# HGRN2 fast path: one mid-chunk reference for each 128-token chunk, rescaled running state, and a wider fallback test

A Trainium2 kernel in Tile, reviewed for correctness before it was run.

## The reference

~~~python
import math
import jax, jax.numpy as jnp
from jax import lax
import numpy as np
D_MODEL = 1024
BATCH = 1
SEQ = 1024
DEPTH = 1
DEC_BATCH = 8
DEC_SEQ = 4
PAST_LEN = 8192
PAGE_SIZE = 128
MIX_WIDTH = D_MODEL
A_WIDTH = MIX_WIDTH // 2
B_WIDTH = MIX_WIDTH - A_WIDTH
A_HEAD_DIM = 128
A_KEY_DIM = 128
A_HEADS = A_WIDTH // A_HEAD_DIM
A_QK = A_HEADS * A_KEY_DIM
CONV_WIDTH = 31
CHUNK = 64
EPS = 1e-6
IN_WIDTH = A_QK + A_QK + A_WIDTH + A_WIDTH + 2 * B_WIDTH + B_WIDTH
kernel_name = "hymba_hgrn2_conformer_conv_step"
def rmsnorm(x, g):
    xf = x.astype(jnp.float32)
    y = xf * lax.rsqrt(jnp.mean(xf * xf, axis=-1, keepdims=True) + EPS)
    return (y * g.astype(jnp.float32)).astype(x.dtype)
def layernorm(x, g, b):
    xf = x.astype(jnp.float32)
    mu = jnp.mean(xf, axis=-1, keepdims=True)
    var = jnp.mean(jnp.square(xf - mu), axis=-1, keepdims=True)
    y = (xf - mu) * lax.rsqrt(var + EPS)
    return (y * g.astype(jnp.float32) + b.astype(jnp.float32)).astype(x.dtype)
def hgrn2_chunked(q, k, v, logf, s0):
    n, t, h, dk = q.shape
    dv = v.shape[-1]
    c = math.gcd(t, CHUNK)
    nc = t // c
    def to_chunks(a):
        return a.astype(jnp.float32).reshape(n, nc, c, h, a.shape[-1]).transpose(1, 0, 3, 2, 4)
    qc, kc, vc, gc = to_chunks(q), to_chunks(k), to_chunks(v), to_chunks(logf)
    causal = jnp.tril(jnp.ones((c, c), dtype=bool))[:, :, None]
    def step(s, inp):
        qb, kb, vb, gb = inp
        g = jnp.cumsum(gb, axis=2)
        diff = g[:, :, :, None, :] - g[:, :, None, :, :]
        decay = jnp.exp(jnp.where(causal, diff, -jnp.inf))
        scores = jnp.einsum('nhtd,nhsd,nhtsd->nhts', qb, kb, decay)
        o = (jnp.einsum('nhts,nhsv->nhtv', scores, vb)
             + jnp.einsum('nhtd,nhdv->nhtv', qb * jnp.exp(g), s))
        g_last = g[:, :, -1:, :]
        s_new = (jnp.exp(g_last[:, :, 0, :])[..., None] * s
                 + jnp.einsum('nhsd,nhsv->nhdv', kb * jnp.exp(g_last - g), vb))
        return s_new, o
    s_fin, oc = lax.scan(step, s0.astype(jnp.float32), (qc, kc, vc, gc))
    o = oc.transpose(1, 0, 3, 2, 4).reshape(n, t, h, dv)
    return o, s_fin
def causal_dwconv(u, buf, w, b):
    full = jnp.concatenate([buf.astype(u.dtype), u], axis=1)
    y = lax.conv_general_dilated(full, w.astype(u.dtype)[:, None, :], (1,), 'VALID',
                                 dimension_numbers=('NWC', 'WIO', 'NWC'),
                                 feature_group_count=u.shape[-1])
    return y + b.astype(u.dtype), full[:, -(CONV_WIDTH - 1):]
def mixer_layer(x, s0, conv_buf, norm_g, w_in, lb, a_norm_g, b_glu, conv_w, conv_b, ln_g, ln_b, w_out):
    n, t, _ = x.shape
    h = rmsnorm(x, norm_g)
    proj = h @ w_in.astype(h.dtype)
    s1 = A_QK
    s2 = s1 + A_QK
    s3 = s2 + A_WIDTH
    s4 = s3 + A_WIDTH
    s5 = s4 + 2 * B_WIDTH
    q, fp, i, za, glu, zb = jnp.split(proj, [s1, s2, s3, s4, s5], axis=-1)
    q = jax.nn.silu(q)
    lbf = lb.astype(jnp.float32)
    f = lbf + (1.0 - lbf) * jax.nn.sigmoid(fp.astype(jnp.float32))
    k = 1.0 - f
    logf = jnp.log(f)
    heads = lambda a, d: a.reshape(n, t, A_HEADS, d)
    o_a, s_new = hgrn2_chunked(heads(q, A_KEY_DIM), heads(k, A_KEY_DIM),
                               heads(i, A_HEAD_DIM), heads(logf, A_KEY_DIM), s0)
    o_a = rmsnorm(o_a, a_norm_g).astype(x.dtype).reshape(n, t, A_WIDTH) * jax.nn.silu(za)
    glu = glu + b_glu.astype(glu.dtype)
    u = glu[..., :B_WIDTH] * jax.nn.sigmoid(glu[..., B_WIDTH:])
    cv, buf_new = causal_dwconv(u, conv_buf, conv_w, conv_b)
    o_b = jax.nn.silu(layernorm(cv, ln_g, ln_b)) * jax.nn.silu(zb)
    out = jnp.concatenate([o_a, o_b], axis=-1) @ w_out.astype(x.dtype)
    return x + out, s_new, buf_new
def setup_inputs(seed: int = 0) -> dict:
    key = jax.random.key(seed)
    ks = jax.random.split(key, 16)
    f32 = jnp.float32
    return {
        "x_prompt": jax.random.normal(ks[0], (BATCH, SEQ, D_MODEL), f32),
        "x_sample": jax.random.normal(ks[1], (DEC_BATCH, DEC_SEQ, D_MODEL), f32),
        "state_hgrn": 0.5 * jax.random.normal(ks[2], (DEPTH, DEC_BATCH, A_HEADS, A_KEY_DIM, A_HEAD_DIM), f32),
        "state_conv": 0.5 * jax.random.normal(ks[3], (DEPTH, DEC_BATCH, CONV_WIDTH - 1, B_WIDTH), f32),
        "norm_in_g": 1.0 + 0.05 * jax.random.normal(ks[4], (DEPTH, D_MODEL), f32),
        "w_in": jax.random.normal(ks[5], (DEPTH, D_MODEL, IN_WIDTH), f32) * D_MODEL ** -0.5,
        "lb_logits": 0.5 * jax.random.normal(ks[6], (DEPTH + 1, A_QK), f32),
        "hgrn_norm_g": 1.0 + 0.05 * jax.random.normal(ks[7], (DEPTH, A_HEAD_DIM), f32),
        "b_glu": 0.02 * jax.random.normal(ks[8], (DEPTH, 2 * B_WIDTH), f32),
        "conv_w": jax.random.normal(ks[9], (DEPTH, CONV_WIDTH, B_WIDTH), f32) * CONV_WIDTH ** -0.5,
        "conv_b": 0.02 * jax.random.normal(ks[10], (DEPTH, B_WIDTH), f32),
        "ln_g": 1.0 + 0.05 * jax.random.normal(ks[11], (DEPTH, B_WIDTH), f32),
        "ln_b": 0.02 * jax.random.normal(ks[12], (DEPTH, B_WIDTH), f32),
        "w_out": jax.random.normal(ks[13], (DEPTH, MIX_WIDTH, D_MODEL), f32) * MIX_WIDTH ** -0.5,
        "final_norm_g": 1.0 + 0.05 * jax.random.normal(ks[14], (D_MODEL,), f32),
    }
def reference(x_prompt, x_sample, state_hgrn, state_conv, norm_in_g, w_in, lb_logits, hgrn_norm_g,
              b_glu, conv_w, conv_b, ln_g, ln_b, w_out, final_norm_g):
    lb_all = jnp.cumsum(jax.nn.softmax(lb_logits.astype(jnp.float32), axis=0), axis=0)
    hp, hs = x_prompt, x_sample
    sp_list, cp_list, ss_list, cs_list = [], [], [], []
    for l in range(DEPTH):
        lw = (norm_in_g[l], w_in[l], lb_all[l], hgrn_norm_g[l], b_glu[l], conv_w[l], conv_b[l],
              ln_g[l], ln_b[l], w_out[l])
        s0p = jnp.zeros((hp.shape[0], A_HEADS, A_KEY_DIM, A_HEAD_DIM), jnp.float32)
        c0p = jnp.zeros((hp.shape[0], CONV_WIDTH - 1, B_WIDTH), hp.dtype)
        hp, sp, cp = mixer_layer(hp, s0p, c0p, *lw)
        hs, ss, cs = mixer_layer(hs, state_hgrn[l], state_conv[l], *lw)
        sp_list.append(sp)
        cp_list.append(cp)
        ss_list.append(ss)
        cs_list.append(cs)
    y_prompt = rmsnorm(hp, final_norm_g)
    y_sample = rmsnorm(hs, final_norm_g)
    new_state_hgrn_prompt = jnp.stack(sp_list)
    new_state_conv_prompt = jnp.stack(cp_list)
    new_state_hgrn_sample = jnp.stack(ss_list)
    new_state_conv_sample = jnp.stack(cs_list)
    return (y_prompt, y_sample, new_state_hgrn_prompt, new_state_conv_prompt, new_state_hgrn_sample, new_state_conv_sample)
_drawn_inputs = setup_inputs
def setup_inputs(seed=0):
    import zlib
    import numpy as np
    out = dict(_drawn_inputs(seed))
    spreads = {}
    factors = {'hgrn_norm_g': 2.821, 'b_glu': 2.808, 'conv_b': 5.86, 'ln_g': 4.094, 'ln_b': 8.0}
    for name, (base, spread) in spreads.items():
        noise = np.random.default_rng([zlib.crc32(name.encode()), seed]).standard_normal(out[name].shape)
        drawn = base * np.exp(spread * noise) if base else spread * noise
        out[name] = __import__('jax').numpy.asarray(drawn.astype(out[name].dtype))
    for name, factor in factors.items():
        out[name] = (out[name] * factor).astype(out[name].dtype)
    return out
~~~

## The kernel before

This version passed the check below.

Parts that the change does not touch are left out, as marked.

~~~python
import math
from contextlib import ExitStack
from functools import partial
import concourse.bass as bass
import concourse.tile as tile
from concourse import mybir
from concourse.masks import make_identity
F32 = mybir.dt.float32
BF16 = mybir.dt.bfloat16
F32R = mybir.dt.float32r
U8 = mybir.dt.uint8
I32 = mybir.dt.int32
AF = mybir.ActivationFunctionType
ALU = mybir.AluOpType
AX = mybir.AxisListType
P = 128
D = 1024
SEQ = 1024
NB = 8
NS = 4
ST = NB * NS
TOK = SEQ + ST
MB = 352
KO = 8
H = 4
CW = 31
PAD = CW - 1
UW = PAD + SEQ
UEND = UW + NB * (PAD + NS)
EPS = 1e-6
LB_MIN = 0.02
VPOS = 4
LEAD = 10.0
HU = 3
NWARM = 12
X1 = 2
LHP = 2000
HP = 3000
BQ, BF, BI, BZA, BGA, BGB, BZB = 0, 4, 8, 12, 16, 20, 24
C_HG = 0
C_BGLU = 1
C_CW = 9
C_CB = C_CW + 4 * CW
C_LNG = C_CB + 4
C_LNB = C_LNG + 4
C_LOG = C_LNB + 4
C_END = C_LOG + 8
LEVELS = (64, 32, 16, 8, 4, 2, 1)
NMASK = 2 + len(LEVELS)
class Clock:
    def __init__(self, eng, cost):
        self.eng, self.cost, self.ns = eng, cost, 0.0
    def __getattr__(self, name):
        f = getattr(self.eng, name)
        def g(*a, **k):
            self.ns += self.cost(name, a, k)
            return f(*a, **k)
        return g
def _free(ap):
    n = 1
    for d in ap.shape[1:]:
        n *= d
    return n
def _dve_ns(name, a, k):
    n = _free(a[0])
    return 90 + n / 0.96 * (2 if "scan" in name else 1)
def _pe_ns(name, a, k):
    rhs = k.get("rhs")
    n = _free(a[0])
    if rhs is None:
        return 109
    return max(107, n / 2.4) if rhs.dtype == F32R else max(60, 4 * n / 2.4)
def emit(nc, tc, h, fast, flag_out=None):
    HW = 6 if fast else 5
    with ExitStack() as ctx:
        pool = ctx.enter_context(tc.tile_pool(name="sb%d" % fast, bufs=1))
        psp = ctx.enter_context(
            tc.tile_pool(name="ps%d" % fast, bufs=1, space=bass.MemoryType.PSUM)
        )
        def sb(shape, tag, bufs=1, dt=F32):
            return pool.tile(shape, dt, tag=tag, name=tag, bufs=bufs)
        def big(dt=F32, w=TOK):
            return pool.tile([P, 4, w], dt, tag="big", name="big", bufs=6)
        def bank(tag, bufs):
            return psp.tile([P, 512], F32, tag=tag, name=tag, bufs=bufs)
        def mmbank():
            return bank("mm", 4)
        def aux():
            return bank("aux", 2)
        S = nc.scalar
        V, T = Clock(nc.vector, _dve_ns), Clock(nc.tensor, _pe_ns)
        ident = sb([P, P], "ident")
        make_identity(nc, ident)
        eps = sb([P, 1], "eps")
        nc.vector.memset(eps, EPS)
        avgr = sb([P, P], "avg", dt=F32R)
        avg = avgr.bitcast(F32)
        av = sb([P, P], "st", 5)
        nc.vector.memset(av, 1.0 / P)
        nc.vector.tensor_copy(avgr, av)
# ... lines 101 to 103 left out
        gin = sb([P, D], "u", 2)
        vt = sb([P, 8, 512], "vt")
        vs = sb([P, P], "vs")
        xsT = sb([P, KO, ST], "ho", 2)
        X = {"raw": 1, "u": 2, "wh": 2, "qkg": 5}
        XTAG = ("raw", "u", "wh", "wh", "raw", "qkg", "u", "wh", "qkg")
        def load_x(tb):
            n = P if tb < 8 else ST
            xr = sb([P, D], XTAG[tb], X[XTAG[tb]])
            src = h["xp"][tb * P : (tb + 1) * P, :] if tb < 8 else h["xs"]
            nc.sync.dma_start(xr[0:n, :], src)
            return xr, n
        def prep_x(tb, xr, n):
            sq = sb([P, 1], "ss", 4)
            junk = sb([P, D], "hw", HW, BF16)
            S.activation(junk[0:n, :], xr[0:n, :], AF.Square, accum_out=sq[0:n, :])
            S.activation(sq[0:n, :], sq[0:n, :], AF.Ln, bias=eps[0:n, :], scale=1.0 / D)
            S.activation(sq[0:n, :], sq[0:n, :], AF.Exp, scale=-0.5)
            V.scalar_tensor_tensor(
                xr[0:n, :], xr[0:n, :], sq[0:n, :], gin[0:n, :], ALU.mult, ALU.mult
            )
            for hf in range(2):
                tp = aux() if hf else mmbank()
                for k in range(4):
                    ko = hf * 4 + k
                    T.transpose(
                        tp[:, k * n : (k + 1) * n],
                        xr[0:n, ko * P : (ko + 1) * P],
                        ident[0:n, 0:n],
                    )
                src = tp[:, 0 : 4 * n].rearrange("p (k t) -> p k t", t=n)
                hi = xT[0][hf][:, :, tb * P : tb * P + n]
                S.copy(hi, src)
                if tb == 8:
                    S.copy(xsT[:, 4 * hf : 4 * hf + 4, :], src)
                V.tensor_tensor(
                    xT[1][hf][:, :, tb * P : tb * P + n], src, hi.bitcast(F32), ALU.subtract
                )
        def v_block(tb):
# ... lines 143 to 180 left out
        for j in range(4):
            dst = wih[:, 2 * j : 2 * j + 2, :]
            S.copy(dst, wrs[j])
            wil.append(sb([P, 2, 512], "qkg", 5, F32R))
            V.tensor_tensor(wil[j], wrs[j], dst.bitcast(F32), ALU.subtract)
            if j == X1:
                prep_x(1, *xs[1])
        prep_x(8, *xs[8])
        vps = mmbank()
        for j in range(4):
            for k in range(2):
# ... lines 192 to 199 left out
                )
        S.copy(vs, vps[:, 0:P])
        for tb in range(2, 8):
            prep_x(tb, *load_x(tb))
        cols = sb([P, C_END], "cols")
        nc.sync.dma_start(cols, h["cols"])
        nmask = 1 if fast else NMASK
        masks = sb([P, nmask, P], "masks", dt=U8)
        smask = sb([P, nmask, ST], "smask", dt=U8)
        for m0 in range(0, nmask, 5):
            m1 = min(nmask, m0 + 5)
            mr = sb([P, 5, P], "raw", 1, I32)
            nc.sync.dma_start(mr[:, 0 : m1 - m0, :], h["masks"][:, m0:m1, :])
# ... lines 213 to 231 left out
        nc.sync.dma_start(bones, h["bones"])
        ptss = sb([P, ST], "pts")
        nc.gpsimd.memset(ptss, 0.0)
        lb = sb([P, 4], "lb")
        omlb = sb([P, 4], "omlb")
        nomlb = sb([P, 4], "nomlb")
        l0 = cols[:, C_LOG : C_LOG + 4]
        l1 = cols[:, C_LOG + 4 : C_LOG + 8]
        lt = sb([P, 12], "lt")
        V.tensor_tensor(lt[:, 0:4], l0, l1, ALU.max)
        V.tensor_tensor(lt[:, 4:8], l0, lt[:, 0:4], ALU.subtract)
        V.tensor_tensor(lt[:, 8:12], l1, lt[:, 0:4], ALU.subtract)
        S.activation(lt[:, 4:12], lt[:, 4:12], AF.Exp)
        V.tensor_tensor(lt[:, 0:4], lt[:, 4:8], lt[:, 8:12], ALU.add)
        V.reciprocal(lt[:, 0:4], lt[:, 0:4])
        V.tensor_tensor(lb, lt[:, 4:8], lt[:, 0:4], ALU.mult)
        V.tensor_scalar(omlb, lb, -1.0, 1.0, ALU.mult, ALU.add)
        V.tensor_scalar(nomlb, lb, -1.0, None, ALU.add)
        wsum = sb([P, 60], "wsum")
        cb2 = sb([P, 4], "cb2")
        wv4 = cols[:, C_CW : C_CW + 4 * CW].rearrange("p (c j) -> p c j", j=CW)
        V.tensor_tensor(
            wsum.rearrange("p (c j) -> p c j", j=15), wv4[:, :, 0:30:2], wv4[:, :, 1:30:2], ALU.add
        )
        V.tensor_tensor(
            cb2, cols[:, C_CB : C_CB + 4], cols[:, C_CB : C_CB + 4], ALU.add
        )
        def load_w(blk):
            with tc.high_priority(HP):
                wr = sb([P, KO, P], "wraw", 2)
                nc.sync.dma_start(wr, h["win"][blk])
                hi = sb([P, KO, P], "wh", 2, F32R)
                lo = sb([P, KO, P], "wl", 2, F32R)
                S.copy(hi, wr)
                V.tensor_tensor(lo, wr, hi.bitcast(F32), ALU.subtract)
            return hi, lo
        def after(ins, prev):
            tc.add_manual_dep(
# ... lines 270 to 289 left out
        def pump():
            for _ in range(HU):
                step(hq)
            while bg and V.ns < T.ns + LEAD * 1000:
                step(bg)
        def project(w, evac, ndrain, nbs=(2, 0, 1), more=()):
            pss = []
            for nb in range(3):
                ps = mmbank()
                i = 0
                for ko in range(KO):
                    for a, b in ((0, 0), (0, 1), (1, 0)):
# ... lines 302 to 308 left out
                        i += 1
                pss.append(ps)
                if nb < 2 and ndrain:
                    pump()
            with tc.high_priority(HP):
                last = None
                for nb in nbs:
                    for ins in evac(nb, pss[nb][:, 0:MB]):
                        if last is not None:
                            after(ins, last)
                        last = ins
                for f in more:
                    ins = f()
                    after(ins, last)
                    last = ins
                if last is not None:
                    lnexp_after(last)
            if ndrain:
                pump()
        def act_into(dst, func, bias=0.0):
            def f(nb, ps):
                return [S.activation(dst[:, nb * MB : (nb + 1) * MB], ps, func, bias=bias)]
            return f
        cv = big()
        late = {}
        def hgrn(hd, q, k, g):
            vcols = slice(hd * P, (hd + 1) * P)
            rows = slice(hd * ST, (hd + 1) * ST)
            ptps = late["ptps"]
            st = None
            for hf in range(2):
                c0 = hf * 512
                gv = g[:, c0 : c0 + 512]
                qv = q[:, c0 : c0 + 512]
                kv = k[:, c0 : c0 + 512]
                def hw():
                    return sb([P, 512], "hw", HW)
                def rel(blk, idx, src=gv, n=512, mk=hw):
                    d = mk()
                    v = src.rearrange("p (c t) -> p c t", t=blk)
                    V.tensor_tensor(
                        d.rearrange("p (c t) -> p c t", t=blk),
                        v,
                        v[:, :, idx : idx + 1].to_broadcast([P, n // blk, blk]),
                        ALU.subtract,
                    )
                    return d
                def level(hs, src=gv, n=512, mk=hw, qq=qv, kk=kv):
                    blk = 2 * hs
                    d = rel(blk, hs - 1, src, n, mk)
                    d3 = d.rearrange("p (c t) -> p c t", t=blk)
                    q3 = qq.rearrange("p (c t) -> p c t", t=blk)
                    k3 = kk.rearrange("p (c t) -> p c t", t=blk)
                    l, r = slice(0, hs), slice(hs, blk)
                    S.activation(d3[:, :, l], d3[:, :, l], AF.Exp, scale=-1.0)
                    S.activation(d3[:, :, r], d3[:, :, r], AF.Exp)
                    V.tensor_tensor(d3[:, :, l], d3[:, :, l], k3[:, :, l], ALU.mult)
                    V.tensor_tensor(d3[:, :, r], d3[:, :, r], q3[:, :, r], ALU.mult)
                    return d
                def base(blk, idx, src=gv, n=512, mk=hw, qq=qv, kk=kv):
                    d = rel(blk, idx, src, n, mk)
                    kb = mk()
                    S.activation(kb, d, AF.Exp, scale=-1.0)
                    S.activation(d, d, AF.Exp)
                    V.tensor_tensor(kb, kb, kk, ALU.mult)
                    V.tensor_tensor(d, d, qq, ALU.mult)
                    return d, kb
                def masked(dst, src, m):
                    V.copy_predicated(dst, m, src)
                eg = sb([P, 4], "eg", 2)
                S.activation(eg, gv.rearrange("p (c t) -> p c t", t=P)[:, :, P - 1], AF.Exp)
                ki = hw()
                for c in range(4):
                    S.activation(
                        ki[:, c * P : (c + 1) * P],
                        gv[:, c * P : (c + 1) * P],
                        AF.Exp,
                        bias=gv[:, (c + 1) * P - 1 : (c + 1) * P],
                        scale=-1.0,
                    )
                V.tensor_tensor(ki, ki, kv, ALU.mult)
                kps = aux()
                for c in range(4):
                    T.transpose(kps[:, c * P : (c + 1) * P], ki[:, c * P : (c + 1) * P], ident)
                kT = sb([P, 512], "ho", 2)
                S.copy(kT, kps)
                yield
                dps = aux()
                for c in range(4):
                    T.matmul(
                        dps[:, c * P : (c + 1) * P],
                        lhsT=kT[:, c * P : (c + 1) * P],
                        rhs=vt[:, hf * 4 + c, vcols],
                        start=True,
                        stop=True,
                    )
                sts = []
                for c in range(4):
                    sts.append(st)
                    ns = sb([P, P], "st", 5)
                    dp = dps[:, c * P : (c + 1) * P]
                    if st is None:
                        V.tensor_copy(ns, dp)
                    else:
                        V.scalar_tensor_tensor(
                            ns, st, eg[:, c : c + 1], dp, ALU.mult, ALU.add
                        )
                    st = ns
                yield
                if fast:
                    a64 = level(64)
                    a32 = level(32)
                    yield
                    qb, kb = base(32, 15)
                    yield
                    for pr in range(2):
                        for c in (2 * pr, 2 * pr + 1):
                            o = c * P
                            T.matmul(
                                ptps[0:64, o + 64 : o + 128],
                                lhsT=a64[:, o : o + 64],
                                rhs=a64[:, o + 64 : o + 128],
                                start=True,
                                stop=True,
                            )
                            for j in range(4):
                                b0 = o + 32 * j
                                T.matmul(
                                    ptps[32 * j : 32 * j + 32, b0 : b0 + 32],
                                    lhsT=kb[:, b0 : b0 + 32],
                                    rhs=qb[:, b0 : b0 + 32],
                                    start=True,
                                    stop=True,
                                    tile_position=(0, 32 * j),
                                )
                            for j in (0, 2):
                                b0 = o + 32 * j
                                T.matmul(
                                    ptps[32 * j : 32 * j + 32, b0 + 32 : b0 + 64],
                                    lhsT=a32[:, b0 : b0 + 32],
                                    rhs=a32[:, b0 + 32 : b0 + 64],
                                    start=True,
                                    stop=True,
                                    tile_position=(0, 32 * j),
                                )
                        masked(
                            pts[pr],
                            ptps[:, pr * 256 : pr * 256 + 256].rearrange("p (c t) -> p c t", t=P),
                            masks[:, 0:1, :].to_broadcast([P, 2, P]),
                        )
                else:
                    for i, hs in enumerate(LEVELS + (0,)):
                        if hs:
                            a = b = level(hs)
                        else:
                            a, b = kv, qv
                        for c in range(4):
                            T.matmul(
                                ptps[:, c * P : (c + 1) * P],
                                lhsT=a[:, c * P : (c + 1) * P],
                                rhs=b[:, c * P : (c + 1) * P],
                                start=True,
                                stop=True,
                            )
                        for pr in range(2):
                            masked(
                                pts[pr],
                                ptps[:, pr * 256 : pr * 256 + 256].rearrange(
                                    "p (c t) -> p c t", t=P
                                ),
                                masks[:, 1 + i : 2 + i, :].to_broadcast([P, 2, P]),
                            )
                yield
                qi = hw()
                S.activation(qi, gv, AF.Exp)
                V.tensor_tensor(qi, qi, qv, ALU.mult)
                ops = bank("ops", 1)
                for c in range(4):
                    oc = ops[:, c * P : (c + 1) * P]
                    if sts[c] is not None:
                        T.matmul(
                            oc, lhsT=sts[c], rhs=qi[:, c * P : (c + 1) * P], start=True, stop=False
                        )
                    T.matmul(
                        oc,
                        lhsT=vt[:, hf * 4 + c, vcols],
                        rhs=pts[c // 2][:, c % 2, :],
                        start=(sts[c] is None),
                        stop=True,
                    )
                yield
                yield from head_norm(hd, c0, 512, ops)
            nc.sync.dma_start(h["o_hp"][hd], st)
            yield
            gv, qv, kv = (t[:, SEQ:TOK] for t in (g, q, k))
            def sm():
                return sb([P, ST], "sm", 8)
            s0 = sb([P, NB, P], "raw", 1)
            nc.sync.dma_start(s0, h["sh"][hd])
            eg = sb([P, NB], "egs", 2)
            S.activation(eg, gv.rearrange("p (c t) -> p c t", t=NS)[:, :, NS - 1], AF.Exp)
            ki = rel(NS, NS - 1, gv, ST, sm)
            S.activation(ki, ki, AF.Exp, scale=-1.0)
            k4 = sb([P, 4, ST], "kts", 3)
            V.tensor_tensor(
                k4,
                ki.unsqueeze(1).to_broadcast([P, 4, ST]),
                kv.unsqueeze(1).to_broadcast([P, 4, ST]),
                ALU.mult,
            )
            kps = aux()
            T.transpose(kps[:, 0:P], k4.rearrange("p a t -> p (a t)"), ident)
            T.matmul(
                kps[:, P : 2 * P],
                lhsT=bones[rows, :],
                rhs=vs[rows, :],
                start=True,
                stop=True,
                tile_position=(hd * ST, 0),
            )
            kT = sb([P, P], "kts", 3, F32R)
            vr = sb([P, P], "kts", 3, F32R)
            S.copy(kT, kps[:, 0:P])
            S.copy(vr, kps[:, P : 2 * P])
            for dst, src, r0, r1 in ((kT, 0, 2, 4), (vr, P, 1, 2), (vr, P, 3, 4)):
                rr = slice(r0 * ST, r1 * ST)
                V.tensor_tensor(
                    dst[rr], kps[rr, src : src + P], dst[rr].bitcast(F32), ALU.subtract
                )
            qi = sm()
            S.activation(qi, gv, AF.Exp)
            qz = qzs[0]
            V.tensor_tensor(
                qz.rearrange("p (b t) -> p b t", t=ST + NS)[:, :, 0:NS],
                qi.rearrange("p (b t) -> p b t", t=NS),
                qv.rearrange("p (b t) -> p b t", t=NS),
                ALU.mult,
            )
            yield
            sps = aux()
            if fast:
                qb, kb = base(NS, 1, gv, ST, sm, qv, kv)
                pairs = [(kb, qb)]
            else:
                pairs = []
                for hs in LEVELS[-2:]:
                    a = level(hs, gv, ST, sm, qv, kv)
                    pairs.append((a, a))
                pairs.append((kv, qv))
            for i, (a, b) in enumerate(pairs):
                sp = sps[rows, i * ST : (i + 1) * ST]
                T.matmul(sp, lhsT=a, rhs=b, start=True, stop=True, tile_position=(0, hd * ST))
                mi = 0 if fast else NMASK - 3 + i
                V.copy_predicated(ptss[rows, :], smask[rows, mi, :], sp)
            ops = bank("ops", 1)
            T.matmul(
                ops[:, 0:ST],
# ... lines 566 to 610 left out
            hdone.add(hd)
        def head_norm(hd, c0, n, ops):
            lo = sb([P, 512], "ho", 2, F32R)
            hi = sb([P, 512], "ho", 2, F32R)
# ... lines 615 to 626 left out
        def conv(c, u):
# ... lines 628 to 674 left out
            for i in range(14, -1, -1):
# ... lines 676 to 680 left out
                yield
        def glu_evac(u, func, bias):
            us = u[:, UW:UEND].rearrange("p (b t) -> p b t", t=PAD + NS)
            def f(nb, ps):
# ... lines 685 to 697 left out
        ORD = "gb0 ga0 gb1 ga1 f0 q0 f1 q1 gb2 ga2 f2 q2 gb3 ga3 f3 q3"
# ... lines 699 to 706 left out
        def mean(ps, hi, lo):
            T.matmul(ps, lhsT=avgr, rhs=hi, start=True, stop=False)
            T.matmul(ps, lhsT=avgr, rhs=lo, start=False, stop=True)
        def ln_pre():
            s = sb([P, TOK], "qkg", 5)
            V.tensor_tensor(s, cv[:, 0, :], cv[:, 1, :], ALU.add)
            V.tensor_tensor(s, s, cv[:, 2, :], ALU.add)
            ln_state["s"] = s
        zb = []
        def ln_main():
            s = ln_state["s"]
            for nb in range(3):
                cs = slice(nb * MB, (nb + 1) * MB)
                with tc.high_priority(LHP):
                    V.tensor_tensor(s[:, cs], s[:, cs], cv[:, 3, cs], ALU.add)
                    mp = bank("ptps", 1)
                    hi, lo = (sb([P, MB], "cq", 2, F32R) for _ in range(2))
                    S.activation(hi, s[:, cs], AF.Copy, scale=0.25)
                    V.scalar_tensor_tensor(
                        lo, s[:, cs], 0.25, hi.bitcast(F32), ALU.mult, ALU.subtract
                    )
                    mean(mp[:, 0:MB], hi, lo)
                    V.tensor_tensor(
                        cv[:, :, cs],
                        cv[:, :, cs],
                        mp[:, 0:MB].unsqueeze(1).to_broadcast([P, 4, MB]),
                        ALU.subtract,
                    )
                    sq = sb([P, 4, MB], "u", 2)
                    S.activation(sq, cv[:, :, cs], AF.Square, scale=0.5)
                    V.tensor_tensor(sq[:, 0:2], sq[:, 0:2], sq[:, 2:4], ALU.add)
                    V.tensor_tensor(sq[:, 0], sq[:, 0], sq[:, 1], ALU.add)
                    vp = aux()
                    hi, lo = (sb([P, MB], "cq", 2, F32R) for _ in range(2))
                    S.copy(hi, sq[:, 0])
                    V.tensor_tensor(lo, sq[:, 0], hi.bitcast(F32), ALU.subtract)
                    mean(vp[:, 0:MB], hi, lo)
                    r = sq[:, 1]
                    S.activation(r, vp[:, 0:MB], AF.Ln, bias=eps)
                    S.activation(r, r, AF.Exp, scale=-0.5)
                    V.tensor_tensor(
                        cv[:, :, cs],
                        cv[:, :, cs],
                        r.unsqueeze(1).to_broadcast([P, 4, MB]),
                        ALU.mult,
                    )
                ln_state["done"].append(nb)
                yield
        def ln_silu(c, nb):
            cs = slice(nb * MB, (nb + 1) * MB)
            return S.activation(
                cv[:, c, cs],
                cv[:, c, cs],
                AF.Silu,
                bias=cols[:, C_LNB + c : C_LNB + c + 1],
                scale=cols[:, C_LNG + c : C_LNG + c + 1],
            )
        def ln_gate(nb, cs=range(4)):
            ts = slice(nb * MB, (nb + 1) * MB)
            for c in cs:
                V.tensor_tensor(cv[:, c, ts], cv[:, c, ts], zb[c][:, ts], ALU.mult)
        for i, (kind, c) in enumerate(order):
            if i == VPOS:
                t0 = T.ns
                for tb in range(8):
                    v_block(tb)
                T.ns = t0
                ptps = bank("ptps", 1)
                V.memset(ptps, 0.0)
                late["ptps"] = ptps
                mixa = late["mixa"] = big()
            if i + 1 < len(order):
                ws.append(load_w(base_of[order[i + 1][0]] + order[i + 1][1]))
            w = ws.pop(0)
            nd = 1
            if kind == "gb":
                u = sb([P, 4 * MB], "u", 2)
                nc.gpsimd.memset(u[:, 0:PAD], 0.0)
                nc.sync.dma_start(
                    u[:, UW:UEND].rearrange("p (b t) -> p b t", t=PAD + NS)[:, :, 0:PAD], h["sc"][c]
                )
                cur["u"] = u
                project(
                    w, glu_evac(u, AF.Sigmoid, cols[:, C_BGLU + 4 + c : C_BGLU + 5 + c]), nd
                )
            elif kind == "ga":
                u = cur["u"]
                project(w, glu_evac(u, None, cols[:, C_BGLU + c : C_BGLU + c + 1]), nd)
                nc.sync.dma_start(h["o_cp"][c], u[:, SEQ:UW])
                nc.sync.dma_start(
                    h["o_cs"][c],
                    u[:, UW:UEND].rearrange("p (b t) -> p b t", t=PAD + NS)[:, :, NS:],
                )
                bg.append(conv(c, u))
                if c == 3:
                    def lnp():
                        ln_pre()
                        yield
                    bg.insert(len(bg) - 1, lnp())
                    bg.append(ln_main())
            elif kind == "f":
                kt = sb([P, TOK], "qkg", 5)
                g = sb([P, TOK], "qkg", 5)
                project(w, act_into(kt, AF.Sigmoid), nd)
                S.activation(g, kt, AF.Ln, bias=lb[:, c : c + 1], scale=omlb[:, c : c + 1])
                S.activation(
                    kt, kt, AF.Identity, bias=omlb[:, c : c + 1], scale=nomlb[:, c : c + 1]
                )
                for hf in range(4):
                    gs = g[:, hf * 256 : hf * 256 + 256]
                    V.tensor_tensor_scan(gs, rst, gs, 0.0, ALU.mult, ALU.add)
                gs = g[:, SEQ:TOK]
                V.tensor_tensor_scan(gs, rsts, gs, 0.0, ALU.mult, ALU.add)
                cur["kt"], cur["g"] = kt, g
            elif kind == "q":
                q = sb([P, TOK], "qkg", 5)
                project(w, act_into(q, AF.Silu), nd)
                hq.append(hgrn(c, q, cur["kt"], cur["g"]))
            elif kind == "za":
                z = silu_tile()
# ... lines 827 to 829 left out
                V.tensor_tensor(mixa[:, c, :], mixa[:, c, :], z, ALU.mult)
            else:
                z = silu_tile()
                zb.append(z)
                if c == 2:
                    while not ln_state["done"]:
# ... lines 836 to 843 left out
                    for nb in range(n0):
                        ln_gate(nb, range(3))
                elif c == 3:
                    drain(1000)
                    project(
                        w,
                        act_into(z, AF.Silu),
                        0,
                        (0, 1, 2),
                        more=[partial(ln_silu, j, nb) for nb in range(n0, 3) for j in range(4)],
                    )
                    for nb in range(3):
                        ln_gate(nb, range(3, 4) if nb < n0 else range(4))
                else:
                    project(w, act_into(z, AF.Silu), nd)
            if kind == "ga" and c == 0:
                V.ns = T.ns
        if flag_out is not None:
            lmin = sb([P, 1], "lmin")
            V.tensor_reduce(lmin, lb, axis=AX.X, op=ALU.min)
            fp = aux()
            T.matmul(fp[0:1, 0:P], lhsT=lmin, rhs=ident, start=True, stop=True)
            fm = sb([1, 1], "fm")
            V.tensor_reduce(fm, fp[0:1, 0:P], axis=AX.X, op=ALU.min)
            V.tensor_scalar(flag_out, fm, LB_MIN, None, ALU.is_lt)
        wo = []
        hi0 = pool.tile([P, 4, D], F32R, tag="vt", name="vt", bufs=1)
        hi1 = lo1 = None
        for ko in range(KO):
            tag, bufs = ("raw", 1) if ko % 3 == 2 else ("wraw", 2)
            wr = sb([P, D], tag, bufs)
            nc.sync.dma_start(wr, h["wo"][:, ko, :])
            if ko < 4:
                hi = hi0[:, ko, :]
                los = [
                    sb([P, 512], *(("hw", HW) if ko < 3 else ("cq", 2)), F32R)
                    for _ in range(2 if fast or ko != 2 else 1)
                ]
                if len(los) < 2:
                    los.append(sb([P, 512], "qkg", 5, F32R))
            else:
                if ko == 4:
                    hi1 = big(F32R, D)
                    lo1 = big(F32R, D)
                hi = hi1[:, ko - 4, :]
                los = [lo1[:, ko - 4, 0:512], lo1[:, ko - 4, 512:D]]
            S.copy(hi, wr)
            if ko < 4:
                for j in range(2):
                    js = slice(512 * j, 512 * j + 512)
                    V.tensor_tensor(los[j], wr[:, js], hi[:, js].bitcast(F32), ALU.subtract)
            else:
                V.tensor_tensor(lo1[:, ko - 4, :], wr, hi.bitcast(F32), ALU.subtract)
            wo.append((hi, los))
        gfin = sb([P, D], "qkg", 5)
        nc.sync.dma_start(gfin, h["gfin"].partition_broadcast(P))
        def newton(y, v):
            V.scalar_tensor_tensor(v, y, y, v, ALU.mult, ALU.mult)
            V.tensor_scalar(v, v, -0.5, 1.5, ALU.mult, ALU.add)
            V.tensor_tensor(y, y, v, ALU.mult)
        def sample_out():
            ops_s = bank("ops", 1)
            for ko in range(KO):
                hi, los = wo[ko]
                m = (mixa if ko < 4 else cv)[:, ko % 4, SEQ:TOK]
                parts = (
                    lambda q: hi.bitcast(F32)[:, q * 256 : (q + 1) * 256],
                    lambda q: los[q // 2].bitcast(F32)[:, q % 2 * 256 : q % 2 * 256 + 256],
                )
                for i, w in enumerate(parts):
                    col_tiles(ops_s, 256, ko == 0 and i == 0, ko == KO - 1 and i == 1, m, w)
            ys = sb([P, 256], "ho", 2)
            nc.sync.dma_start(ys, h["xs4"])
            gs = sb([P, 256], "rst")
            nc.sync.dma_start(gs, h["gfin4"])
            V.tensor_tensor(ys, ops_s[:, 0:256], ys, ALU.add)
            sq = sb([P, 1], "ss", 4)
            junk = sb([P, 512], "ho", 2)
            S.activation(junk[:, 0:256], ys, AF.Square, accum_out=sq)
            sp = aux()
            T.matmul(sp[:, 0:1], lhsT=bones, rhs=sq, start=True, stop=True)
            sq = sb([P, 1], "ss", 4)
            v0 = sb([P, 1], "ss", 4)
            V.tensor_scalar(v0, sp[:, 0:1], 1.0 / D, EPS, ALU.mult, ALU.add)
            S.activation(sq, v0, AF.Ln)
            S.activation(sq, sq, AF.Exp, scale=-0.5)
            newton(sq, v0)
            V.scalar_tensor_tensor(ys, ys, sq, gs, ALU.mult, ALU.mult)
            nc.sync.dma_start(h["o_ys"], ys)
        def split_mix(tb):
            ts = slice(tb * P, (tb + 1) * P)
            hi = sb([P, KO, P], "wh", 2, F32R)
            lo = sb([P, KO, P], "wl", 2, F32R)
            for gi, m in enumerate((mixa, cv)):
                hv = hi[:, 4 * gi : 4 * gi + 4, :]
                S.copy(hv, m[:, :, ts])
                V.tensor_tensor(
                    lo[:, 4 * gi : 4 * gi + 4, :], m[:, :, ts], hv.bitcast(F32), ALU.subtract
                )
            return hi, lo
# ... lines 944 to 1004 left out
def program(nc, tc, h, fallback=True):
    with tc.tile_pool(name="flag", bufs=1) as fp:
        flag = fp.tile([1, 1], I32, name="flag")
# ... lines 1008 to 1012 left out
def _layout(i):
# ... lines 1014 to 1030 left out
    smask = np.tile(smask, (4, 1, 1))
# ... lines 1032 to 1065 left out
_OUT = {
# ... lines 1067 to 1073 left out
def kernel(**inputs):
# ... lines 1075 to 1080 left out
    for name, a in arrays.items():
        h[name] = nc.dram_tensor(
            name, a.shape, mybir.dt.from_np(a.dtype), kind="ExternalInput"
        ).ap()
    for name, shape in _OUT.items():
        h[name] = nc.dram_tensor(name, shape, F32, kind="ExternalOutput").ap()
# ... lines 1087 to 1099 left out
~~~

## The change

The fast path drops the separate 64/32-block decay levels. One pair per chunk, q·exp(g−g_mid) and k·exp(g_mid−g), now serves the score matmul, the state update and the inter-chunk query. The running state is kept relative to each chunk's midpoint, `eg` carries it from one midpoint to the next, and one final multiply restores the output state. Half-chunk decay ranges are stored in `rng`, and the fallback flag is also raised when any range falls below −60. This removes vector, activation and small-matmul work and frees one `hw` buffer.

~~~diff
--- before.py
+++ after.py
@@ -28,8 +28,9 @@
 UW = PAD + SEQ
 UEND = UW + NB * (PAD + NS)
 EPS = 1e-6
 LB_MIN = 0.02
+RANGE = 60.0
 VPOS = 4
 LEAD = 10.0
 HU = 3
 NWARM = 12
@@ -70,9 +71,9 @@
     if rhs is None:
         return 109
     return max(107, n / 2.4) if rhs.dtype == F32R else max(60, 4 * n / 2.4)
 def emit(nc, tc, h, fast, flag_out=None):
-    HW = 6 if fast else 5
+    HW = 5
     with ExitStack() as ctx:
         pool = ctx.enter_context(tc.tile_pool(name="sb%d" % fast, bufs=1))
         psp = ctx.enter_context(
             tc.tile_pool(name="ps%d" % fast, bufs=1, space=bass.MemoryType.PSUM)
@@ -246,8 +247,10 @@
         V.reciprocal(lt[:, 0:4], lt[:, 0:4])
         V.tensor_tensor(lb, lt[:, 4:8], lt[:, 0:4], ALU.mult)
         V.tensor_scalar(omlb, lb, -1.0, 1.0, ALU.mult, ALU.add)
         V.tensor_scalar(nomlb, lb, -1.0, None, ALU.add)
+        if fast:
+            rng = sb([P, H, 16], "rng")
         wsum = sb([P, 60], "wsum")
         cb2 = sb([P, 4], "cb2")
         wv4 = cols[:, C_CW : C_CW + 4 * CW].rearrange("p (c j) -> p c j", j=CW)
         V.tensor_tensor(
@@ -335,8 +338,17 @@
             vcols = slice(hd * P, (hd + 1) * P)
             rows = slice(hd * ST, (hd + 1) * ST)
             ptps = late["ptps"]
             st = None
+            if fast:
+                gc = g[:, 0:SEQ].rearrange("p (c t) -> p c t", t=P)
+                r0, r1 = rng[:, hd, 0:8], rng[:, hd, 8:16]
+                V.tensor_copy(r0, gc[:, :, P // 2 - 1])
+                V.tensor_tensor(r1, gc[:, :, P - 1], r0, ALU.subtract)
+                eg = sb([P, 9], "eg", 2)
+                V.tensor_tensor(eg[:, 1:8], r0[:, 1:8], r1[:, 0:7], ALU.add)
+                V.tensor_copy(eg[:, 8:9], r1[:, 7:8])
+                S.activation(eg[:, 1:9], eg[:, 1:9], AF.Exp)
             for hf in range(2):
                 c0 = hf * 512
                 gv = g[:, c0 : c0 + 512]
                 qv = q[:, c0 : c0 + 512]
@@ -374,90 +386,99 @@
                     V.tensor_tensor(d, d, qq, ALU.mult)
                     return d, kb
                 def masked(dst, src, m):
                     V.copy_predicated(dst, m, src)
-                eg = sb([P, 4], "eg", 2)
-                S.activation(eg, gv.rearrange("p (c t) -> p c t", t=P)[:, :, P - 1], AF.Exp)
-                ki = hw()
-                for c in range(4):
-                    S.activation(
-                        ki[:, c * P : (c + 1) * P],
-                        gv[:, c * P : (c + 1) * P],
-                        AF.Exp,
-                        bias=gv[:, (c + 1) * P - 1 : (c + 1) * P],
-                        scale=-1.0,
-                    )
-                V.tensor_tensor(ki, ki, kv, ALU.mult)
-                kps = aux()
-                for c in range(4):
-                    T.transpose(kps[:, c * P : (c + 1) * P], ki[:, c * P : (c + 1) * P], ident)
-                kT = sb([P, 512], "ho", 2)
-                S.copy(kT, kps)
-                yield
-                dps = aux()
-                for c in range(4):
-                    T.matmul(
-                        dps[:, c * P : (c + 1) * P],
-                        lhsT=kT[:, c * P : (c + 1) * P],
-                        rhs=vt[:, hf * 4 + c, vcols],
-                        start=True,
-                        stop=True,
-                    )
-                sts = []
-                for c in range(4):
-                    sts.append(st)
-                    ns = sb([P, P], "st", 5)
-                    dp = dps[:, c * P : (c + 1) * P]
-                    if st is None:
-                        V.tensor_copy(ns, dp)
-                    else:
-                        V.scalar_tensor_tensor(
-                            ns, st, eg[:, c : c + 1], dp, ALU.mult, ALU.add
-                        )
-                    st = ns
-                yield
                 if fast:
-                    a64 = level(64)
-                    a32 = level(32)
+                    qb, kb = base(P, P // 2 - 1)
                     yield
-                    qb, kb = base(32, 15)
-                    yield
+                    kps = aux()
+                    for c in range(4):
+                        T.transpose(kps[:, c * P : (c + 1) * P], kb[:, c * P : (c + 1) * P], ident)
+                    kT = sb([P, 512], "ho", 2)
+                    S.copy(kT, kps)
+                    for c in range(4):
+                        cs = slice(c * P, (c + 1) * P)
+                        T.matmul(ptps[:, cs], lhsT=kb[:, cs], rhs=qb[:, cs], start=True, stop=True)
                     for pr in range(2):
-                        for c in (2 * pr, 2 * pr + 1):
-                            o = c * P
-                            T.matmul(
-                                ptps[0:64, o + 64 : o + 128],
-                                lhsT=a64[:, o : o + 64],
-                                rhs=a64[:, o + 64 : o + 128],
-                                start=True,
-                                stop=True,
-                            )
-                            for j in range(4):
-                                b0 = o + 32 * j
-                                T.matmul(
-                                    ptps[32 * j : 32 * j + 32, b0 : b0 + 32],
-                                    lhsT=kb[:, b0 : b0 + 32],
-                                    rhs=qb[:, b0 : b0 + 32],
-                                    start=True,
-                                    stop=True,
-                                    tile_position=(0, 32 * j),
-                                )
-                            for j in (0, 2):
-                                b0 = o + 32 * j
-                                T.matmul(
-                                    ptps[32 * j : 32 * j + 32, b0 + 32 : b0 + 64],
-                                    lhsT=a32[:, b0 : b0 + 32],
-                                    rhs=a32[:, b0 + 32 : b0 + 64],
-                                    start=True,
-                                    stop=True,
-                                    tile_position=(0, 32 * j),
-                                )
                         masked(
                             pts[pr],
                             ptps[:, pr * 256 : pr * 256 + 256].rearrange("p (c t) -> p c t", t=P),
                             masks[:, 0:1, :].to_broadcast([P, 2, P]),
                         )
+                    qi = hw()
+                    q0 = P if hf == 0 else 0
+                    V.tensor_tensor(
+                        qi[:, q0:].rearrange("p (c t) -> p c t", t=P),
+                        qb[:, q0:].rearrange("p (c t) -> p c t", t=P),
+                        eg[:, hf * 4 + q0 // P : hf * 4 + 4].unsqueeze(2).to_broadcast(
+                            [P, 4 - q0 // P, P]
+                        ),
+                        ALU.mult,
+                    )
+                    yield
+                    dps = aux()
+                    for c in range(4):
+                        T.matmul(
+                            dps[:, c * P : (c + 1) * P],
+                            lhsT=kT[:, c * P : (c + 1) * P],
+                            rhs=vt[:, hf * 4 + c, vcols],
+                            start=True,
+                            stop=True,
+                        )
+                    sts = []
+                    for c in range(4):
+                        sts.append(st)
+                        ns = sb([P, P], "st", 5)
+                        dp = dps[:, c * P : (c + 1) * P]
+                        if st is None:
+                            V.tensor_copy(ns, dp)
+                        else:
+                            cc = hf * 4 + c
+                            V.scalar_tensor_tensor(
+                                ns, st, eg[:, cc : cc + 1], dp, ALU.mult, ALU.add
+                            )
+                        st = ns
                 else:
+                    eg = sb([P, 4], "eg", 2)
+                    S.activation(eg, gv.rearrange("p (c t) -> p c t", t=P)[:, :, P - 1], AF.Exp)
+                    ki = hw()
+                    for c in range(4):
+                        S.activation(
+                            ki[:, c * P : (c + 1) * P],
+                            gv[:, c * P : (c + 1) * P],
+                            AF.Exp,
+                            bias=gv[:, (c + 1) * P - 1 : (c + 1) * P],
+                            scale=-1.0,
+                        )
+                    V.tensor_tensor(ki, ki, kv, ALU.mult)
+                    kps = aux()
+                    for c in range(4):
+                        T.transpose(kps[:, c * P : (c + 1) * P], ki[:, c * P : (c + 1) * P], ident)
+                    kT = sb([P, 512], "ho", 2)
+                    S.copy(kT, kps)
+                    yield
+                    dps = aux()
+                    for c in range(4):
+                        T.matmul(
+                            dps[:, c * P : (c + 1) * P],
+                            lhsT=kT[:, c * P : (c + 1) * P],
+                            rhs=vt[:, hf * 4 + c, vcols],
+                            start=True,
+                            stop=True,
+                        )
+                    sts = []
+                    for c in range(4):
+                        sts.append(st)
+                        ns = sb([P, P], "st", 5)
+                        dp = dps[:, c * P : (c + 1) * P]
+                        if st is None:
+                            V.tensor_copy(ns, dp)
+                        else:
+                            V.scalar_tensor_tensor(
+                                ns, st, eg[:, c : c + 1], dp, ALU.mult, ALU.add
+                            )
+                        st = ns
+                    yield
                     for i, hs in enumerate(LEVELS + (0,)):
                         if hs:
                             a = b = level(hs)
                         else:
@@ -477,12 +498,13 @@
                                     "p (c t) -> p c t", t=P
                                 ),
                                 masks[:, 1 + i : 2 + i, :].to_broadcast([P, 2, P]),
                             )
+                    yield
+                    qi = hw()
+                    S.activation(qi, gv, AF.Exp)
+                    V.tensor_tensor(qi, qi, qv, ALU.mult)
                 yield
-                qi = hw()
-                S.activation(qi, gv, AF.Exp)
-                V.tensor_tensor(qi, qi, qv, ALU.mult)
                 ops = bank("ops", 1)
                 for c in range(4):
                     oc = ops[:, c * P : (c + 1) * P]
                     if sts[c] is not None:
@@ -497,8 +519,12 @@
                         stop=True,
                     )
                 yield
                 yield from head_norm(hd, c0, 512, ops)
+            if fast:
+                end = sb([P, P], "st", 5)
+                V.tensor_scalar(end, st, eg[:, 8:9], None, ALU.mult)
+                st = end
             nc.sync.dma_start(h["o_hp"][hd], st)
             yield
             gv, qv, kv = (t[:, SEQ:TOK] for t in (g, q, k))
             def sm():
@@ -770,11 +796,9 @@
                 t0 = T.ns
                 for tb in range(8):
                     v_block(tb)
                 T.ns = t0
-                ptps = bank("ptps", 1)
-                V.memset(ptps, 0.0)
-                late["ptps"] = ptps
+                late["ptps"] = bank("ptps", 1)
                 mixa = late["mixa"] = big()
             if i + 1 < len(order):
                 ws.append(load_w(base_of[order[i + 1][0]] + order[i + 1][1]))
             w = ws.pop(0)
@@ -858,15 +882,21 @@
                     project(w, act_into(z, AF.Silu), nd)
             if kind == "ga" and c == 0:
                 V.ns = T.ns
         if flag_out is not None:
-            lmin = sb([P, 1], "lmin")
-            V.tensor_reduce(lmin, lb, axis=AX.X, op=ALU.min)
+            bad = sb([P, 2], "lmin")
+            V.tensor_reduce(bad[:, 0:1], lb, axis=AX.X, op=ALU.min)
+            V.tensor_reduce(
+                bad[:, 1:2], rng.rearrange("p h c -> p (h c)"), axis=AX.X, op=ALU.min
+            )
+            V.tensor_scalar(bad[:, 0:1], bad[:, 0:1], LB_MIN, None, ALU.is_lt)
+            V.tensor_scalar(bad[:, 1:2], bad[:, 1:2], -RANGE, None, ALU.is_lt)
+            V.tensor_tensor(bad[:, 0:1], bad[:, 0:1], bad[:, 1:2], ALU.max)
             fp = aux()
-            T.matmul(fp[0:1, 0:P], lhsT=lmin, rhs=ident, start=True, stop=True)
+            T.matmul(fp[0:1, 0:P], lhsT=bad[:, 0:1], rhs=ident, start=True, stop=True)
             fm = sb([1, 1], "fm")
-            V.tensor_reduce(fm, fp[0:1, 0:P], axis=AX.X, op=ALU.min)
-            V.tensor_scalar(flag_out, fm, LB_MIN, None, ALU.is_lt)
+            V.tensor_reduce(fm, fp[0:1, 0:P], axis=AX.X, op=ALU.max)
+            V.tensor_scalar(flag_out, fm, 0.5, None, ALU.is_gt)
         wo = []
         hi0 = pool.tile([P, 4, D], F32R, tag="vt", name="vt", bufs=1)
         hi1 = lo1 = None
         for ko in range(KO):
@@ -876,9 +906,9 @@
             if ko < 4:
                 hi = hi0[:, ko, :]
                 los = [
                     sb([P, 512], *(("hw", HW) if ko < 3 else ("cq", 2)), F32R)
-                    for _ in range(2 if fast or ko != 2 else 1)
+                    for _ in range(2 if ko != 2 else 1)
                 ]
                 if len(los) < 2:
                     los.append(sb([P, 512], "qkg", 5, F32R))
             else:
~~~

## The check

The check is the build for the chip, then a run in the instruction-level simulator with its race detector on. The run must end, and the outputs must be finite and agree with the reference within bounds. The ways it can end:

A. it passes
B. a data race: two accesses to the same memory (SBUF, PSUM or DRAM) that nothing orders, a PSUM bank conflict among them
C. a semaphore race: a wait that different increments can meet, or an increment or clear that is not ordered with a wait and can change what the wait sees
D. deadlock or hang: instructions wait on each other for ever, whether the build finds the cycle, the simulator stops, or the run times out
E. NaN or inf turns up in an output or on the way
F. wrong values: finite, but they differ from the reference by more than the check allows
G. a read of memory that was never written or still holds another tile's data, or an access out of bounds
H. the build refuses the kernel: no space, an operand or instruction that the hardware rules do not allow, or a check of the builder such as low-precision accumulation
I. the chip stops the program with an error

## The review, before the run

**State algebra.** With r0 = g_mid and r1 = g_end − g_mid, the true state is S_c = exp(r1_c)·st_c. The recurrence is then st_c = exp(r0_c + r1_{c−1})·st_{c−1} + Σ kb·v.
- `eg[:, 1:8]` is `r0[:, 1:8] + r1[:, 0:7]`, and the update uses `eg[:, cc : cc + 1]` with cc = hf*4+c. These agree.
- `eg[:, 8:9]` holds r1_7, and `end` applies it before the store to `o_hp`.
- The inter-chunk query is qb·eg[c], which matches.

**Uninitialised reads.**
- `eg[:, 0]` is never written. `qi` starts at column 1 for hf=0, and chunk 0 takes the `st is None` branch, so it is never read.
- `qi[:, 0:P]` is unwritten in half 0, but the matmul on it is skipped because `sts[0]` is None.
- The `ptps` memset is gone. Each of the four score matmuls now writes `ptps[:, cs]` on all 128 partitions, so all 512 columns are written before `masked` reads them. The slow path also writes full blocks.
- `rng` has 64 columns and each head fills its 16. The flag reduction comes after the order loop and its `drain(1000)`.

**Slots.**
- `hw`: a half needs qb, kb and qi, three of five. The output weights take 2+2+1 and spill one tile to `qkg`, the arrangement the slow path already used.
- `st`: ns3..ns7 fill five slots. `end` takes ns3's slot, whose last reader is the second half's ops matmul, emitted earlier.
- `ho`: kT, then lo and hi, in the same order as before.
- `eg`: one tile per head, two slots.
- SBUF falls by 2 KiB per partition for `hw` and rises by 256 bytes for `rng`.

**PSUM.** The banks are still 4 mm + 2 aux + 1 ops + 1 ptps = 8. Each score matmul is a single start/stop group with its own columns. Tile orders `masked` after the matmuls, and the next half's writes after `masked`.

**Emission order.** A fast half now has two fewer yields and less vector time, so `pump` interleaves `bg` differently. `ln_main` reuses tag `ptps` after head 3. Head 3's second `masked` now comes within roughly the first projection after q3, earlier than before. Convolution 3 may also finish sooner. `ln_main` holds nothing that head 3 visibly needs, so no slot cycle appears.

**Flag.** `bad` becomes 0/1, and its columns are merged with max. The row is moved by a matmul against `ident`, reduced by max and compared with 0.5. Types and shapes fit.

**Numerics, the place of least trust.** The score matmul also forms the non-causal triangle, where factors reach exp(−r0)·exp(−r1). At the permitted −60 per half that is e^120, beyond fp32's e^88.7.

For the drawn inputs, the smallest of 512 `lb` values should be near 0.10. Mean −log f is then about 0.66 per token. A half-chunk is about 42 and up to 47, so the flag stays low. A whole chunk is about 84 with deviation 4.3, so the worst of eight is near 90. The q·k factor takes off one or two. The largest non-causal score thus lands close to the fp32 limit and may overflow.

`masked` is `copy_predicated` under the causal mask, so an inf there never reaches `pts` or an output. It matters only if the check rejects non-finite PSUM values on the way.

Causal products have exponent at most 0. kb and qb alone stay near e^47, so transposes and state matmuls remain finite.

`eg` near e^−90 would be subnormal. Flushing it would drop one channel's carried term for the first few tokens of a chunk, which is small. Rounding d at magnitude 47 costs about 2e-6 in the exponent. The ScalarE page's measured `exp` error of 165 ULP is about 2e-5.

**Residual.** The guard is too loose as a general bound, but the expected data stay inside what the outputs tolerate.

A 0.58, B 0.02, C 0.01, D 0.05, E 0.21, F 0.07, G 0.03, H 0.02, I 0.01

Forecast: A

## The result

The version produced NaN or inf.

~~~text
NonfiniteError: ptps_1022 has 23 nonfinite elements, 0.0701904296875%
~~~

## The repair

A later version passed the same check. Against the failing version:

~~~diff
--- before.py
+++ after.py
@@ -391,19 +391,27 @@
                     qb, kb = base(P, P // 2 - 1)
                     yield
                     kps = aux()
                     for c in range(4):
                         T.transpose(kps[:, c * P : (c + 1) * P], kb[:, c * P : (c + 1) * P], ident)
                     kT = sb([P, 512], "ho", 2)
                     S.copy(kT, kps)
                     for c in range(4):
                         cs = slice(c * P, (c + 1) * P)
-                        T.matmul(ptps[:, cs], lhsT=kb[:, cs], rhs=qb[:, cs], start=True, stop=True)
+                        c1, ce = c * P + P // 2, c * P + P
+                        T.matmul(
+                            ptps[0:64, cs], lhsT=kb[:, c * P : c1], rhs=qb[:, cs],
+                            start=True, stop=True,
+                        )
+                        T.matmul(
+                            ptps[64:P, c1:ce], lhsT=kb[:, c1:ce], rhs=qb[:, c1:ce],
+                            start=True, stop=True, tile_position=(0, 64),
+                        )
                     for pr in range(2):
                         masked(
                             pts[pr],
                             ptps[:, pr * 256 : pr * 256 + 256].rearrange("p (c t) -> p c t", t=P),
                             masks[:, 0:1, :].to_broadcast([P, 2, P]),
                         )
                     qi = hw()
                     q0 = P if hf == 0 else 0
                     V.tensor_tensor(
@@ -791,19 +799,21 @@
             ts = slice(nb * MB, (nb + 1) * MB)
             for c in cs:
                 V.tensor_tensor(cv[:, c, ts], cv[:, c, ts], zb[c][:, ts], ALU.mult)
         for i, (kind, c) in enumerate(order):
             if i == VPOS:
                 t0 = T.ns
                 for tb in range(8):
                     v_block(tb)
                 T.ns = t0
-                late["ptps"] = bank("ptps", 1)
+                ptps = bank("ptps", 1)
+                V.memset(ptps, 0.0)
+                late["ptps"] = ptps
                 mixa = late["mixa"] = big()
             if i + 1 < len(order):
                 ws.append(load_w(base_of[order[i + 1][0]] + order[i + 1][1]))
             w = ws.pop(0)
             nd = 1
             if kind == "gb":
                 u = sb([P, 4 * MB], "u", 2)
                 nc.gpsimd.memset(u[:, 0:PAD], 0.0)
                 nc.sync.dma_start(
~~~

## Which parts matter

Each of these was run through the same check:

- only the part of the repair at lines 400 to 400 (from `T.matmul(ptps[:, cs], lhsT=kb[:, cs], rhs=qb[:, cs], start=True, stop=`) of the failing version: read memory that it had not written, or went out of bounds ("RuntimeError: Attempt to read data for psum tensor ptps_1022 (id: 41) accessed memory that's potentially conflicting with /   - ptps_996 (line 86, ")
- only the part of the repair at lines 800 to 800 (from `late["ptps"] = bank("ptps", 1)`) of the failing version: produced NaN or inf, as before

## Why

The fault is the new score matmul:

`T.matmul(ptps[:, cs], lhsT=kb[:, cs], rhs=qb[:, cs], start=True, stop=True)`

With `base(P, P // 2 - 1)`, kb holds k·exp(g_mid − g) and qb holds q·exp(g − g_mid) over a whole 128-token chunk. Entry (s, t) of the output is a sum over 128 channels of q·k·exp(g_t − g_s). As g falls through a chunk, the exponent is at most 0 where t ≥ s. Where t < s it is positive.

In the quadrant s ≥ 64, t < 64 both factors grow. kb approaches exp(−r1) and qb approaches exp(−r0), so near the corner the exponent is close to the decay of the whole chunk. fp32 ends at about e^88.7. The guard allows 60 for each half separately, hence up to about 120 for the product.

The printed share identifies the reader. 23 elements at 0.0701904296875% means a view of 32768 elements, which is 128 × 256. That is the size of the source of `masked`, `ptps[:, pr * 256 : pr * 256 + 256]`. The tool therefore objects when `copy_predicated` reads the block, although the causal mask is meant to drop those entries.

The older code did not form these products. In `level`, the left factor is exp(g_mid − g) and the right factor exp(g − g_mid), so neither exceeds its k or q. For the prompt, two-sided factors were used within 32-token blocks; the sample path uses them within 4-token blocks, before and after.

The repair replaces the matmul by two. Rows 0:64 take all columns, and rows 64:128 take only columns 64:128. The quadrant s ≥ 64, t < 64, which is entirely non-causal, is no longer computed.

In each remaining quadrant at most one factor grows. Under the guard a sum stays below about 128·e^60 ≈ e^65 times q·k, so the limit of 60 per half now fits. This cures the overflow within the guard; it does not merely hide it.

The restored `V.memset(ptps, 0.0)` does not touch the overflow: alone, the result was NaN or inf as before. It is needed because `masked` still reads all 256 columns, including the quadrant that no matmul now writes. With the matmul change alone, the run stopped on a read of `ptps_1022` "potentially conflicting with" `ptps_996`. One memset suffices for all heads, because they share one `ptps` tile and no score matmul of the fast path writes that quadrant afterwards. The two parts passed only together.

Lowering `RANGE` alone should not help: the fast path runs its matmuls before `flag_out` is computed (not run).

The evidence does not settle which head, half and pair were read, whether the 23 values were inf or NaN, or what the flag would have been. Inputs beyond the guard can still overflow in the fast path before the fallback is chosen (not run).

## On a chip

Probably only the checker objects for these inputs: the bad values lie where t < s, `copy_predicated` is meant to leave those out, and the next `start=True` matmul overwrites them, as the Trainium skill's PSUM page describes for the first matmul of a group. This rests on the code and that page; the mask contents are left out, and no run on a chip is shown.

## The review in hindsight

The review named the cause and chose another letter. It worked out that the permitted range gives "e^120, beyond fp32's e^88.7", located it in the non-causal triangle, and put the drawn data "close to the fp32 limit".

The step that went wrong was "It matters only if the check rejects non-finite PSUM values on the way." That was left as an open condition, though the wording of case E already answered it: "NaN or inf turns up in an output or on the way". The argument that `masked` keeps inf out of `pts` therefore protected the outputs but not the run.

The estimate itself was also narrow. It took the worst of eight chunks for the one channel with the smallest `lb`, while each score sums 128 channels and four heads contribute. Its own figure, near 90 less one or two against 88.7, was about even odds of an overflow; read with the wording of case E, it did not support 0.21 for E.

Setting the new matmul beside `level` would have shown the change without data: `level` keeps both exponential factors at most 1, while the new pair lets both grow in one quadrant. The findings on `eg`, the state recurrence, slots and full writes of `ptps` are not contradicted by any run.

## What to carry to other kernels

When exp(a − b) is split into two factors around a reference point, bound the product over every element the matmul computes, including those a later mask drops. A limit that keeps each factor within fp32 need not keep their product within it; here 60 per half allowed e^120. In this check a predicated copy counts as a read of its whole source, so non-finite values that the mask is meant to drop can still stop the run. If the offending block is skipped instead, those bytes must still be initialised before the wide read.
